# A change to a kernel

A Trainium2 kernel in raw Bass. Each change is traced through the code before it is run; then its result is given, and at the end why.

## The inputs

From the reference program:

~~~python
D_MODEL = 1024
BATCH = 1
SEQ = 1024
DEPTH = 2
DEC_BATCH = 8
DEC_SEQ = 1
PAST_LEN = 4096
PAGE_SIZE = 128
HEAD_DIM = 64
N_RET_HEADS = 4
N_MLSTM_HEADS = 4
N_GDN_HEADS = 4
N_NSA_HEADS = 4
D_RET = N_RET_HEADS * HEAD_DIM
D_MLSTM = N_MLSTM_HEADS * HEAD_DIM
D_GDN = N_GDN_HEADS * HEAD_DIM
D_NSA = N_NSA_HEADS * HEAD_DIM
D_MIX = D_RET + D_MLSTM + D_GDN + D_NSA
CHUNK = 64
GDN_CONV = 4
NSA_KV_ROWS = 6
NSA_CACHE_ROWS = 4
CMP_STRIDE = 16
CMP_LEN = 2 * CMP_STRIDE
SLC_BLOCK = 64
SLC_TOPK = 16
WINDOW = 512
Q_BLOCK = 128
T5_BUCKETS = 32
T5_MAX_DIST = 1024
ROPE_BASE = 10000.0
D_FF = 2816
FFN_CONV = 3
EPS = 1e-6
IN_WIDTHS = (D_RET, D_RET, D_RET, D_RET,
             D_MLSTM, D_MLSTM, D_MLSTM, N_MLSTM_HEADS, N_MLSTM_HEADS, D_MLSTM,
             3 * D_GDN, N_GDN_HEADS, N_GDN_HEADS, D_GDN,
             D_NSA, NSA_KV_ROWS * HEAD_DIM, 3 * N_NSA_HEADS)
D_IN = sum(IN_WIDTHS)
IN_SPLITS = tuple(int(s) for s in np.cumsum(IN_WIDTHS)[:-1])
~~~

The reference program's inputs, by name, type and shape:

~~~text
x_prompt: float32 [1, 1024, 1024]
x_sample: float32 [8, 1, 1024]
cache_nsa_kv: float32 [2, 320, 128, 4, 64]
cache_swa_kv: float32 [2, 8, 512, 2, 64]
state_ret: float32 [2, 8, 4, 64, 64]
state_mlstm_C: float32 [2, 8, 4, 64, 64]
state_mlstm_n: float32 [2, 8, 4, 64]
state_mlstm_m: float32 [2, 8, 4]
state_gdn: float32 [2, 8, 4, 64, 64]
state_gdn_conv: float32 [2, 8, 3, 768]
state_ffn_conv: float32 [2, 8, 2, 2816]
page_table: int32 [8, 32]
rel_bias: float32 [32, 4]
norm_pre_mix: float32 [2, 1024]
w_in: float32 [2, 1024, 3740]
mlstm_b_i: float32 [2, 4]
mlstm_b_f: float32 [2, 4]
gdn_conv_w: float32 [2, 4, 768]
gdn_A_log: float32 [2, 4]
gdn_dt_bias: float32 [2, 4]
nsa_cmp_pe: float32 [2, 32, 2, 64]
nsa_cmp_w: float32 [2, 2, 32, 64, 64]
ret_norm: float32 [2, 256]
mlstm_norm: float32 [2, 256]
gdn_norm: float32 [2, 256]
w_out: float32 [2, 1024, 1024]
norm_post_mix: float32 [2, 1024]
norm_pre_ffn: float32 [2, 1024]
w_ffn_gate: float32 [2, 1024, 2816]
w_ffn_up: float32 [2, 1024, 2816]
ffn_conv_w: float32 [2, 3, 2816]
w_ffn_down: float32 [2, 2816, 1024]
norm_post_ffn: float32 [2, 1024]
~~~

## The kernel

This version passes the check below. Parts that the changes do not touch are left out, as marked.

~~~python
import math
from contextlib import ExitStack
import numpy as np
import concourse.bass as bass
from concourse import mybir
F32 = mybir.dt.float32
F32R = mybir.dt.float32r
I32 = mybir.dt.int32
ALU = mybir.AluOpType
ACT = mybir.ActivationFunctionType
AX = mybir.AxisListType
ds = bass.ds
P = 128
D = 1024
KD = D // P
SEQ = 1024
NB = 8
DEPTH = 2
NT = SEQ // P
TT = NT + 1
TOK = SEQ + NB
ROWS = TT * P
XROWS = ROWS + 3 * P
PADROWS = 8
DIN = 3740
ZC = 374
NZ = DIN // ZC
# ... lines 28 to 31 left out
HD = 64
H = 4
NEG = -1.0e30
EPS = 1e-6
# ... lines 36 to 42 left out
NQ, NKV, NG = 3088, 3344, 3728
# ... lines 44 to 51 left out
class Loads:
    def __init__(self, eng, sem):
        self.eng, self.sem, self.n = eng, sem, 0
    def __call__(self, out, in_, slow=False):
        self.eng.dma_start(out, in_, allow_slow_non_contiguous=slow).then_inc(self.sem, 16)
        self.n += 16
    def all_in(self):
        self.eng.wait_ge(self.sem, self.n)
class Kit:
    def __init__(self, nc, ctx):
        self.nc, self.ctx = nc, ctx
        self.sems, self.stage_ctx, self.nums = {}, ExitStack(), set()
    def sem(self, name):
        if name not in self.sems:
            self.sems[name] = self.stage_ctx.enter_context(self.nc.semaphore(name))
            self.nums.add(self.sems[name].num)
        return self.sems[name]
    def next_stage(self):
        self.stage_ctx.close()
        self.sems, self.stage_ctx = {}, ExitStack()
    def clear(self, kept=None):
        if kept is not None:
            self.nc.gpsimd.sem_clear(kept)
        self.nc.gpsimd.sem_clear(range(min(self.nums), max(self.nums) + 1))
        self.nc.all_engine_barrier(sem_only=True)
def program(nc, io):
    with ExitStack() as ctx:
        kit = Kit(nc, ctx)
        S = kit.sem
        def sb(c, name, shape, dt=F32):
            return c.enter_context(nc.sbuf_tensor(name, shape, dt))
        ps = ctx.enter_context(nc.psum_tensor("ps", [P, 8, 512], F32))
        ident = sb(ctx, "ident", [P, P])
        mhalf = sb(ctx, "mhalf", [P, 16])
        zrow = sb(ctx, "zrow", [P, 1024])
        x_cur = nc.dram_tensor("x_cur", (XROWS, D), F32, kind="Internal").ap()
        z = nc.dram_tensor("z", (PADROWS + ROWS, DIN), F32, kind="Internal").ap()
        y_mix = nc.dram_tensor("y_mix", (XROWS, D), F32, kind="Internal").ap()
        wdist = nc.dram_tensor("wdist", (H, P, TWC), F32, kind="Internal").ap()
        f_all = nc.dram_tensor("f_all", (NF, P, TOK), F32, kind="Internal").ap()
        kept = ctx.enter_context(nc.semaphore("kept"))
        page_in = [ctx.enter_context(nc.semaphore(f"page_in{k}")) for k in range(NHALF)]
        tabs = SampleTables(nc, ctx)
        env = dict(locals())
        with nc.Block() as b:
            @b.vector
            def _(dve):
                link = Link(dve, S("v"))
                link(nc.vector.memset(zrow[:], 0.0))
                link(nc.vector.memset(mhalf[:], -0.5), S("zeroed"))
            @b.sync
            def _(sp):
# ... lines 104 to 108 left out
                for r in range(TOK, XROWS, P):
                    ld(x_cur[r:min(r + P, XROWS), :], zrow[0:min(P, XROWS - r), :])
# ... lines 111 to 114 left out
                ld.all_in()
        kit.clear()
        bias_tables(kit, env, io)
        kit.next_stage()
        sample_tables(kit, env, io, tabs)
        kit.next_stage()
        with nc.Fori(0, DEPTH) as l:
# ... lines 122 to 129 stand in the diff
                mixers(kit, env, io, l)
            with ExitStack() as c:
                h_hi = sb(c, "h2_hi", [P, KD, ROWS], F32R)
                h_lo = sb(c, "h2_lo", [P, KD, ROWS], F32R)
                project_out(kit, env, io, l, h_hi, h_lo)
                kit.next_stage()
                ffn_up(kit, env, io, l, h_hi, h_lo)
                kit.next_stage()
            ffn_down(kit, env, io, l)
            kit.next_stage()
        with nc.Block() as b:
            @b.sync
            def _(sp):
                st = Loads(sp, S("st"))
                st(io["y_prompt"][0], x_cur[0:SEQ, :])
                st(io["y_sample"][:, 0, :], x_cur[SEQ:TOK, :])
# ... lines 146 to 247 stand in the diff
                    if i + 2 < NZ:
                        load(i + 2)
                for q in range(2):
# ... lines 251 to 307 stand in the diff
    x_cur, y_mix = env["x_cur"], env["y_mix"]
    V, A = nc.vector, nc.scalar
    with ExitStack() as c:
        def sb(name, shape, dt=F32):
            return c.enter_context(nc.sbuf_tensor(name, shape, dt))
        raw = sb("po_raw", [P, 2, D])
        w_hi = sb("po_whi", [P, KD, D], F32R)
        w_lo = sb("po_wlo", [P, KD, D], F32R)
        yt = sb("po_y", [P, 3, D])
        xt = sb("po_x", [P, 3, D])
        y_hi = sb("po_yhi", [P, 2, KD, P], F32R)
        y_lo = sb("po_ylo", [P, 2, KD, P], F32R)
        xn = sb("po_xn", [P, 2, D])
        h = sb("po_h", [P, KD, P])
        gb = sb("po_gb", [P, D])
        gT = sb("po_gT", [P, KD])
        ss = sb("po_ss", [P, 6, TT])
        def two_banks(q):
            return ps[:, q:q + 2, :].rearrange("p a n -> p (a n)")
        def turned(q):
            return ps[:, q:q + 2, :].rearrange("p a (k n) -> p (a k) n", k=4)
        def cols(t):
            return slice(t * P, t * P + P)
        def stat(i, t):
            return ss[:, i, t:t + 1]
        with nc.Block(no_gpsimd_drain=True) as b:
            @b.sync
            def _(sp):
                def load_y(t):
                    if t >= 3:
                        sp.wait_ge(S("y_turned"), t - 2)
                    sp.dma_start(yt[:, t % 3], y_mix[rows(t), :]).then_inc(S(f"y_in{t % 3}"), 16)
                def load_x(t):
                    if t >= 3:
                        sp.wait_ge(S("x_normed"), t - 2)
                        sp.wait_ge(S(f"x_stored{t % 3}"), 16 * (t // 3))
                    sp.dma_start(xt[:, t % 3], x_cur[rows(t), :]).then_inc(S(f"x_in{t % 3}"), 16)
# ... lines 345 to 362 left out
                for t in range(TT):
# ... lines 364 to 366 left out
                    sp.dma_start(x_cur[rows(t), :], xt[:, t % 3]).then_inc(S(f"x_stored{t % 3}"), 16)
# ... lines 368 to 372 left out
            def _(pe):
# ... lines 374 to 380 left out
                def mix(t):
# ... lines 382 to 384 left out
                    for n in range(2):
                        out, half = ps[:, 2 * (t % 2) + n, :], slice(n * 512, n * 512 + 512)
# ... lines 387 to 393 left out
                def turn_x(t):
                    pe.wait_ge(S("x_normed"), t + 1)
                    if t:
                        pe.wait_ge(S("h_ready"), t)
# ... lines 398 to 409 left out
            def _(act):
                def w_high(k):
                    act.wait_ge(S(f"w_in{k % 2}"), 16 * (k // 2 + 1))
                    A.activation(w_hi[:, k], raw[:, k % 2], ACT.Copy).then_inc(S("w_high"), 1)
                def y_high(t):
# ... lines 415 to 417 left out
                    A.activation(y_hi[:, t % 2].rearrange("p k n -> p (k n)"), two_banks(6), ACT.Copy).then_inc(S("y_high"), 1)
                def y_square(t):
# ... lines 420 to 422 left out
                    A.activation(xn[:, t % 2], two_banks(2 * (t % 2)), ACT.Square, scale=1.0 / 32.0,
                                 accum_out=stat(0, t)).then_inc(S("y_squared"), 1)
                def x_square(t):
                    act.wait_ge(S("x2_ready"), t + 1)
                    A.activation(xn[:, t % 2], xt[:, t % 3], ACT.Square, scale=1.0 / 32.0,
                                 accum_out=stat(3, t)).then_inc(S("x_squared"), 1)
                def h_high(t):
                    act.wait_ge(S("h_ready"), t + 1)
                    A.activation(h_hi[:, :, cols(t)], h[:], ACT.Copy).then_inc(S("h_high"), 1)
# ... lines 432 to 445 left out
            def _(pool):
                for t in range(TT):
                    for j, (added, done) in enumerate((("y_eps", "y_rms"), ("x_eps", "x_rms"))):
                        pool.wait_ge(S(added), t + 1)
                        nc.gpsimd.tensor_tensor(stat(3 * j + 2, t), stat(3 * j + 1, t), mhalf[:, 0:1], ALU.pow).then_inc(S(done), 1)
# ... lines 451 to 474 left out
                def normed(t):
                    dve.wait_ge(S("x_rms"), t + 1)
                    dve.wait_ge(S("x2_ready"), t + 1)
                    V.tensor_scalar(xn[:, t % 2], xt[:, t % 3], stat(5, t), None, ALU.mult).then_inc(S("x_normed"), 1)
                def h_whole(t):
                    dve.wait_ge(S("x_turned"), t + 1)
                    if t:
                        dve.wait_ge(S("h_low"), t)
                    V.tensor_tensor(h[:], turned(4), gT[:].unsqueeze(2).to_broadcast([P, KD, P]), ALU.mult).then_inc(S("h_ready"), 1)
                def h_rest(t):
                    dve.wait_ge(S("h_high"), t + 1)
                    V.tensor_tensor(h_lo[:, :, cols(t)], h[:], h_hi[:, :, cols(t)].bitcast(F32), ALU.subtract).then_inc(S("h_low"), 1)
# ... lines 487 to 506 left out
    nc, S, ps, ident, f_all = kit.nc, kit.sem, env["ps"], env["ident"], env["f_all"]
    with ExitStack() as c:
        def sb(name, shape, dt=F32):
            return c.enter_context(nc.sbuf_tensor(name, shape, dt))
        side = sb("fu_side", [P, NF, 19])
        raw = [sb(f"fu_raw{q}", [P, 2, KD, P]) for q in range(2)]
        w_hi = [sb(f"fu_hi{q}", [P, 2, KD, P], F32R) for q in range(2)]
        w_lo = [sb(f"fu_lo{q}", [P, 2, KD, P], F32R) for q in range(2)]
# ... lines 515 to 519 left out
        NBK = 7
# ... lines 521 to 526 left out
        with nc.Block(no_gpsimd_drain=True) as b:
# ... lines 528 to 584 left out
                def high(f):
                    act.wait_ge(S(f"w_in{f % 2}"), 32 * (f // 2 + 1))
                    if f >= 2:
                        act.wait_ge(S("summed"), 6 * (f - 1))
                    nc.scalar.activation(w_hi[f % 2][:], raw[f % 2][:], ACT.Copy).then_inc(S("w_high"), 1)
# ... lines 590 to 610 left out
                def low(f):
                    dve.wait_ge(S("w_high"), f + 1)
                    nc.vector.tensor_tensor(w_lo[f % 2][:], raw[f % 2][:], w_hi[f % 2][:].bitcast(F32), ALU.subtract).then_inc(S("w_low"), 1)
# ... lines 614 to 639 left out
def ffn_down(kit, env, io, l):
    nc, S, ps, mhalf, x_cur, f_all = kit.nc, kit.sem, env["ps"], env["mhalf"], env["x_cur"], env["f_all"]
    V, A = nc.vector, nc.scalar
    G = 3
    PAIRS = NF // 2
    RING = 3
# ... lines 646 to 648 left out
        def sb(name, shape, dt=F32):
            return c.enter_context(nc.sbuf_tensor(name, shape, dt))
        raw = sb("fd_raw", [P, RING, 2, D])
        fr = sb("fd_f", [P, RING, 2, G * P])
        w_hi = sb("fd_whi", [P, 2, D], F32R)
        w_lo = sb("fd_wlo", [P, 2, D], F32R)
        f_hi = sb("fd_fhi", [P, 2, G * P], F32R)
        f_lo = sb("fd_flo", [P, 2, G * P], F32R)
        xt = sb("fd_x", [P, TT, D])
        y = sb("fd_y", [P, G, D])
        gb = sb("fd_gb", [P, D])
        junk = sb("fd_j", [P, D])
        ss = sb("fd_ss", [P, 3, TT])
# ... lines 662 to 674 left out
        with nc.Block(no_gpsimd_drain=True) as b:
# ... lines 676 to 730 left out
                def square(t):
                    act.wait_ge(S("y_taken"), t + 1)
                    if t:
                        act.wait_ge(S("y_squared"), t)
                    n = height(t)
                    A.activation(junk[0:n], y[0:n, t % G], ACT.Square, scale=1.0 / 32.0,
                                 accum_out=ss[0:n, 0, t:t + 1]).then_inc(S("y_squared"), 1)
# ... lines 738 to 745 left out
            def _(pool):
                for t in range(TT):
                    n = height(t)
                    pool.wait_ge(S("y_eps"), t + 1)
                    nc.gpsimd.tensor_tensor(ss[0:n, 2, t:t + 1], ss[0:n, 1, t:t + 1], mhalf[0:n, 0:1], ALU.pow).then_inc(S("y_rms"), 1)
# ... lines 751 to 791 left out
def recurrent_prompt(kit, env, io, l, states, beside):
    nc, S, ps, ident, mhalf = kit.nc, kit.sem, env["ps"], env["ident"], env["mhalf"]
    z, y_mix = env["z"], env["y_mix"]
    V, A, G_ = nc.vector, nc.scalar, nc.gpsimd
    W3 = 3 * H * HD
    LEV = 7
    IC, LF, G, MN, MX, AB, AB2, BC, GC, CC, EG, EGE, WE, BETA, BETAH, NEGG, TMP = range(17)
    with ExitStack() as c:
        def sb(name, shape):
            return c.enter_context(nc.sbuf_tensor(name, shape, F32))
# ... lines 802 to 817 left out
        gain = sb("r_gain", [P, NT, 3, 256])
# ... lines 819 to 836 left out
        with ExitStack() as c2:
            def sb2(name, shape):
                return c2.enter_context(nc.sbuf_tensor(name, shape, F32))
# ... lines 840 to 874 left out
                def _(pool):
                    link = Link(pool, S("p"))
                    pool.wait_ge(S("conv_in"), 16 * 5)
                    conv(link, 0)
# ... lines 879 to 895 left out
                def _(pe):
                    pe.wait_ge(S("lf_g"), 1)
                    nc.tensor.matmul(ps[:, 0, 0:64], upper[:], qa[:, LF:G + 1].rearrange("p a t h -> p (a t h)"), start=True, stop=True)
                    nc.tensor.matmul(ps[:, 0, 64:96], ones[:], qa[:, G].rearrange("p t h -> p (t h)"), start=True, stop=True).then_inc(S("sums"), 1)
# ... lines 900 to 928 left out
                    link(V.tensor_tensor(qa[:, WE], qa[:, EGE], qa[:, GC], ALU.subtract), S("cols"))
# ... lines 930 to 952 left out
        o3 = sb("r_o3", [P, 3, H, HD])
# ... lines 954 to 965 left out
            def _(dve):
                V.memset(vm[:], 1.0).then_inc(S("v"), 1)
        kit.clear()
        with nc.Fori(0, NT) as t:
# ... lines 970 to 994 left out
            with nc.Block(no_gpsimd_drain=True) as b:
# ... lines 996 to 1023 left out
                    def turn(n, src, signal):
                        for h in range(H):
                            m = nc.tensor.transpose(ps[0:HD, n, h * P:h * P + P], src[:, h, :], ident[:])
                        m.then_inc(signal, 1)
# ... lines 1028 to 1143 left out
                def _(dve):
# ... lines 1145 to 1252 left out
                    xn = xc[:, nxt, :].rearrange("p a n -> p (a n)")
# ... lines 1254 to 1268 left out
def sample_heads(ld, io, z, dst, a, groups, pitch=256):
# ... lines 1270 to 1274 left out
class PromptStates:
    def __init__(self, nc, ctx):
        def sb(name, shape):
            return ctx.enter_context(nc.sbuf_tensor(name, shape, F32))
# ... lines 1279 to 1282 left out
    def store(self, kit, io, l, sp):
        st = Loads(sp, kit.sem("prompt_states"))
# ... lines 1285 to 1290 left out
class SampleData:
    STATES = ("ret", "mlstm_C", "gdn")
    def __init__(self, nc, ctx):
        def sb(name, shape):
            return ctx.enter_context(nc.sbuf_tensor(name, shape, F32))
        R = H * NB
# ... lines 1297 to 1312 left out
    def load(self, io, z, l, ld):
        rz, mz, mo, taps, cw, gg, sc, par = self.rz, self.mz, self.mo, self.taps, self.cw, self.gg, self.sc, self.par
        gains, rope, nst, mst = self.gains, self.rope, self.nst, self.mst
        R = H * NB
# ... lines 1317 to 1341 left out
    def store(self, kit, io, y_mix, l, sp):
        st = Loads(sp, kit.sem("sample_states"))
# ... lines 1344 to 1351 left out
def recurrent_sample(kit, env, io, l, data, pd):
    nc, S, ps, ident, mhalf, kept = kit.nc, kit.sem, env["ps"], env["ident"], env["mhalf"], env["kept"]
    V, A = nc.vector, nc.scalar
    R = H * NB
# ... lines 1356 to 1361 left out
    with ExitStack() as c:
        def sb(name, shape):
            return c.enter_context(nc.sbuf_tensor(name, shape, F32))
# ... lines 1365 to 1372 left out
        scale = sb("d_scale", [P, 3])
# ... lines 1374 to 1379 left out
        o3 = sb("d_o", [R, 3, HD])
# ... lines 1381 to 1385 left out
        with nc.Block() as b:
            @b.sync
            def _(sp):
                for x in prompt_loads(kit, env, io, l, pd, sp):
                    x.all_in()
            @b.tensor
            def _(pe):
                def spread():
                    pe.wait_ge(S("rows"), 1)
                    pe.wait_ge(S("repT"), 1)
                    nc.tensor.matmul(ps[:, 7, :], rep[:], rows_in[:].rearrange("p a n -> p (a n)"), start=True, stop=True)
                    nc.tensor.matmul(ps[:, 3, 0:3], rep[:], scal[:], start=True, stop=True).then_inc(S("spread"), 1)
                def collect(i, bank):
                    nc.tensor.matmul(ps[0:R, bank, 0:HD], repT[:], part[:, i], start=True, stop=True).then_inc(S("collected"), 1)
                def past():
                    pe.wait_ge(S("g_past"), 1)
                    collect(0, 7)
# ... lines 1403 to 1411 stand in the diff
                    pe.wait_ge(S("m_out"), 1)
# ... lines 1413 to 1419 stand in the diff
                pool.wait_ge(S("g_squares"), 1)
                nc.gpsimd.tensor_tensor(cc(RR, 2), cc(SS, 2), mhalf[0:R, 0:2], ALU.pow).then_inc(S("g_r"), 1)
                pool.wait_ge(S("squares"), 1)
                nc.gpsimd.tensor_tensor(cc(RR3, 3), cc(SS3, 3), mhalf[0:R, 0:3], ALU.pow).then_inc(S("r_ready"), 1)
            @b.scalar
            def _(act):
                link = Link(act, S("a"))
                act.wait_ge(kept, data.loaded)
                for j, src in enumerate((rz[:, 3, :], mo[:], gg[:])):
                    link(A.activation(sg[:, j], src, ACT.Exp, scale=-1.0))
                link(A.activation(cc(EA), par[:, 3:4], ACT.Exp))
                link(A.activation(cc(BT), sc[:, 3:4], ACT.Exp, scale=-1.0), S("sig_exp"))
# ... lines 1432 to 1443 left out
            def _(dve):
# ... lines 1445 to 1501 left out
                link(V.tensor_scalar(rows_in[:, KG], xc[:, 1], cc(RR + 1), None, ALU.mult), S("rows"))
# ... lines 1503 to 1509 left out
                dve.wait_ge(S("spread"), 1)
# ... lines 1511 to 1518 left out
                link(V.scalar_tensor_tensor(ret[:].rearrange("p d e -> p (d e)"), ret[:].rearrange("p d e -> p (d e)"), scale[:, 0:1],
                                            tmp[:].rearrange("p d e -> p (d e)"), ALU.mult, ALU.add))
                dve.wait_ge(S("collected"), 1)
                link(V.tensor_tensor(delta[:], xc[:, 2], ps[0:R, 7, 0:HD], ALU.subtract))
                link(V.tensor_scalar(delta[:], delta[:], cc(BT), None, ALU.mult), S("delta"))
                dot(1, QR, ret, "r_out")
                dve.wait_ge(S("g_spread"), 1)
                outer(KG, ps[:, 3, 0:HD])
                link(V.tensor_tensor(gdn[:], gdn[:], tmp[:], ALU.add))
                dot(2, QG, gdn, "g_out")
# ... lines 1529 to 1542 stand in the diff
                link(V.tensor_tensor(sq[:], o3[:], o3[:], ALU.mult))
                link(V.tensor_reduce(cc(SS3, 3), sq[:], AX.X, ALU.add))
                link(V.tensor_scalar(cc(SS3, 3), cc(SS3, 3), 1.0 / HD, EPS, ALU.mult, ALU.add), S("squares"))
                link(V.tensor_tensor(gains[:, 0:3:2], gains[:, 0:3:2], sg[:, 0:3:2], ALU.mult))
                dve.wait_ge(S("r_ready"), 1)
                link(V.tensor_tensor(y[:], o3[:], cc(RR3, 3).unsqueeze(2).to_broadcast([R, 3, HD]), ALU.mult))
                link(V.tensor_tensor(y[:], y[:], gains[:], ALU.mult))
                prompt_turns_dve(kit, env, pd, dve, link)
        kit.clear(kept)
# ... lines 1552 to 1554 left out
def bias_tables(kit, env, io):
    nc, S, ps = kit.nc, kit.sem, env["ps"]
    V, A = nc.vector, nc.scalar
    with ExitStack() as c:
        def sb(name, shape):
            return c.enter_context(nc.sbuf_tensor(name, shape, F32))
# ... lines 1561 to 1566 left out
            def _(sp):
                ld = Loads(sp, S("ld"))
                ld(rel[0:32, :], io["rel_bias"])
                ld(oneh[:], io["c_onehot"])
                sp.wait_ge(S("rows_ready"), H)
                ld(env["wdist"].rearrange("h p n -> p h n"), rows_sb[:])
                ld.all_in()
            @b.vector
            def _(dve):
                link = Link(dve, S("v"))
                link(V.memset(relb[:], 1.0))
                dve.wait_ge(S("ld"), 32)
                link(V.tensor_copy(relb[0:32], bc(rel[0:32, :], H, [32, H, P])), S("rel_ready"))
                for h in range(H):
                    dve.wait_ge(S("looked_up"), h + 1)
                    link(V.tensor_copy(rows_sb[:, h, :].rearrange("p (a n) -> p a n", a=4), ps[:, 0:4, 0:TWC // 4]), S("rows_ready"))
# ... lines 1583 to 1593 left out
class PromptData:
    def __init__(self, nc, ctx, wb, peadd):
        def sb(name, shape):
            return ctx.enter_context(nc.sbuf_tensor(name, shape, F32))
        self.nc, self.wb, self.peadd = nc, wb, peadd
        self.kTs = sb("p_kTs", [HD, SEQ])
        self.kTw = sb("p_kTw", [HD, SEQ])
        self.qT = sb("p_qT", [HD, H, SEQ])
        self.kc = sb("p_kc", [P, 64])
        self.vc = sb("p_vc", [64, HD])
        self.zk = sb("p_zk", [P, NT, 384])
        self.ng = sb("p_ng", [P, NT, H, 3])
        self.T = sb("p_T", [P, H, SEQ])
        self.TW = sb("p_TW", [P, H, WIN + P])
        self.valid = sb("p_valid", [P, NT])
    def scratch(self, ctx):
# ... lines 1610 to 1618 stand in the diff
    S, z = kit.sem, env["z"]
# ... lines 1620 to 1632 stand in the diff
    for h in range(H):
        base = h * P * TWC + P - 1
        ld2(pd.T[:, h, :], bass.AP(wt, base, [[TWC - 1, P], [1, SEQ]]))
        ld2(pd.TW[:, h, :], bass.AP(wt, base + TL, [[TWC - 1, P], [1, WIN + P]]))
    ld2(pd.valid[:], io["c_valid"])
# ... lines 1638 to 1647 stand in the diff
                pe.wait_ge(S("p_read"), g - 2)
            for i in range(4):
                t = 4 * half + i
# ... lines 1651 to 1672 stand in the diff
    nc, S, ps = kit.nc, kit.sem, env["ps"]
    g = 0
    for kind in range(3 + H):
        for half in range(2):
# ... lines 1677 to 1701 stand in the diff
    kTs, kTw, qT, kc, vc, zk, ng, T, TW, valid = pd.kTs, pd.kTw, pd.qT, pd.kc, pd.vc, pd.zk, pd.ng, pd.T, pd.TW, pd.valid
    WT = WIN // P
    def span(t):
        nk = (t + 1) * P
        w0 = max(0, t - WT) * P
# ... lines 1707 to 1719 left out
    with ExitStack() as c:
        def sb(name, shape):
            return c.enter_context(nc.sbuf_tensor(name, shape, F32))
# ... lines 1723 to 1730 left out
        with nc.Block(no_gpsimd_drain=True) as b:
            @b.tensor
            def _(pe):
                def scores(t, h):
# ... lines 1735 to 1745 left out
                    nc.tensor.matmul(ps[:, 3, P:P + ncm], q, kc[0:HD, 0:ncm], start=True, stop=True).then_inc(S("scored"), 1)
# ... lines 1747 to 1754 left out
                def turn(t, i):
# ... lines 1756 to 1769 left out
                    m.then_inc(S("turned"), 1)
# ... lines 1771 to 1786 left out
            def _(dve):
                link = Link(dve, S("v"))
                def take(t, h):
                    nk, w0, nw, ncm = span(t)
                    dve.wait_ge(S("scored"), 4 * t + h + 1)
                    if t >= 2 and h == 0:
                        dve.wait_ge(S("turned"), first[t - 1])
# ... lines 1794 to 1802 left out
                def scale(t, h):
# ... lines 1804 to 1809 left out
                def copies(t, h):
                    bl = blocks(t)
                    for g in quarter(t, h):
                        i = g - first[t]
                        if i == len(bl):
                            dve.wait_ge(S("turned"), g + 1)
# ... lines 1816 to 1818 left out
                        elif g % 2 == 1:
                            dve.wait_ge(S("turned"), g + 1)
# ... lines 1821 to 1884 left out
NSLOT = 33
WSLOT = 5
NHALF = 7
class SampleTables:
    def __init__(self, nc, ctx):
        def sb(name, shape, dt=F32):
            return ctx.enter_context(nc.sbuf_tensor(name, shape, dt))
# ... lines 1892 to 1895 left out
        self.spread = sb("t_spread", [32, 32, 4])
        self.ones = sb("t_ones", [P, P])
        self.rows = sb("t_rows", [P, DEPTH, 2 * NB], I32)
def sample_tables(kit, env, io, tabs):
    nc, S, ps, ident = kit.nc, kit.sem, env["ps"], env["ident"]
    V = nc.vector
    with ExitStack() as c:
        def sb(name, shape, dt=F32):
            return c.enter_context(nc.sbuf_tensor(name, shape, dt))
# ... lines 1905 to 1920 left out
            def _(pool):
                nc.gpsimd.iota(part[:], [[0, 1]], base=0, channel_multiplier=1).then_inc(S("numbered"), 1)
# ... lines 1923 to 1954 left out
    nc, S, ps, ident, tabs = kit.nc, kit.sem, env["ps"], env["ident"], env["tabs"]
    z, y_mix, page_in = env["z"], env["y_mix"], env["page_in"]
    V, A, G_ = nc.vector, nc.scalar, nc.gpsimd
# ... lines 1958 to 1961 left out
        def sb(name, shape, dt=F32):
            return c.enter_context(nc.sbuf_tensor(name, shape, dt))
# ... lines 1964 to 1978 left out
        ss = sb("e_ss", [P, NB, NSLOT, H])
# ... lines 1980 to 2005 left out
        zq = flat_kT[0:NB, 3072:3724]
# ... lines 2007 to 2475 left out
        wb = c.enter_context(kit.nc.sbuf_tensor("c_wb", [P, 32, P], F32))
        peadd = c.enter_context(kit.nc.sbuf_tensor("c_peadd", [P, 1], F32))
        pd = PromptData(kit.nc, c, wb, peadd)
# ... lines 2479 to 2547 left out
    arrays, io = {}, {}
    for name, a in {**inputs, **constants()}.items():
        arrays[name] = np.ascontiguousarray(a)
        io[name] = nc.dram_tensor(name, a.shape, mybir.dt.from_np(np.asarray(a).dtype), kind="ExternalInput").ap()
    for name, shape in OUTS:
        io[name] = nc.dram_tensor(name, shape, F32, kind="ExternalOutput").ap()
# ... lines 2554 to 2556 left out
~~~

## The check

Each version is built for the chip and then run in the instruction-level simulator with its race detector on. The run must end, and the outputs must be finite and agree with the reference within bounds. A version can fail by a data race, a semaphore race, a deadlock, NaN or inf, wrong values, a read of memory that it has not written, or a refusal by the build. The simulator fills memory that was never written with NaN and refuses most reads of bytes that still belong to an earlier tile.

## Change 1, to the kernel above

~~~diff
--- before.py
+++ after.py
@@ -122,8 +122,6 @@
             with ExitStack() as c:
                 h_hi = sb(c, "h_hi", [P, KD, ROWS], F32R)
                 h_lo = sb(c, "h_lo", [P, KD, ROWS], F32R)
-                norm_to_hT(kit, env, io, l, "norm_pre_mix", h_hi, h_lo)
-                kit.next_stage()
                 project_in(kit, env, io, l, h_hi, h_lo)
             kit.next_stage()
             if io.get("mixers", True):
@@ -146,102 +144,52 @@
                 st.all_in()
 def rows(t, n=P):
     return ds(t * P, n)
-def norm_to_hT(kit, env, io, l, gain, h_hi, h_lo):
-    nc, S, ps, ident, mhalf, x_cur = kit.nc, kit.sem, env["ps"], env["ident"], env["mhalf"], env["x_cur"]
-    G = 3
-    with ExitStack() as c:
-        xt = c.enter_context(nc.sbuf_tensor("n_x", [P, 2, G, D], F32))
-        xn = c.enter_context(nc.sbuf_tensor("n_xn", [P, G, D], F32))
-        h = c.enter_context(nc.sbuf_tensor("n_h", [P, G, KD, P], F32))
-        junk = c.enter_context(nc.sbuf_tensor("n_junk", [P, D], F32))
-        gT = c.enter_context(nc.sbuf_tensor("n_g", [P, KD], F32))
-        ss = c.enter_context(nc.sbuf_tensor("n_ss", [P, 3, G], F32))
-        with nc.Block() as b:
-            @b.sync
-            def _(sp):
-                ld = Loads(sp, S("ld"))
-                ld(xt[:, 0], x_cur[0:G * P, :].rearrange("(g p) n -> p g n", p=P))
-                ld(gT[:], io[gain][ds(l, 1), :].rearrange("a (k p) -> p (a k)", p=P), slow=True)
-                ld.all_in()
-        kit.clear()
-        with nc.Fori(0, TT // G) as t:
-            def x_in(g):
-                return xt[:, ds(t % 2, 1), g, :].rearrange("p a n -> p (a n)")
-            with nc.Block(no_gpsimd_drain=True) as b:
-                @b.sync
-                def _(sp):
-                    ld = Loads(sp, S("next_x"))
-                    ld(xt[:, ds((t + 1) % 2, 1), :, :].rearrange("p a g n -> p (a g) n"),
-                       x_cur[ds((t + 1) * G * P, G * P), :].rearrange("(g p) n -> p g n", p=P))
-                    ld.all_in()
-                @b.scalar
-                def _(act):
-                    for g in range(G):
-                        if g:
-                            act.wait_ge(S("summed"), g)
-                        nc.scalar.activation(junk[:], x_in(g), ACT.Square,
-                                             scale=1.0 / 32.0, accum_out=ss[:, 0, g:g + 1]).then_inc(S("summed"), 1)
-                    for g in range(G):
-                        act.wait_ge(S("h_ready"), 2 * g + 2)
-                        nc.scalar.activation(h_hi[:, :, ds(t * G * P + g * P, P)], h[:, g], ACT.Copy).then_inc(S("hi_ready"), 1)
-                @b.gpsimd
-                def _(pool):
-                    pool.wait_ge(S("eps_added"), 1)
-                    nc.gpsimd.tensor_tensor(ss[:, 2, :], ss[:, 1, :], mhalf[:, 0:G], ALU.pow).then_inc(S("r_ready"), 1)
-                @b.vector
-                def _(dve):
-                    def low(g):
-                        dve.wait_ge(S("hi_ready"), g + 1)
-                        nc.vector.tensor_tensor(h_lo[:, :, ds(t * G * P + g * P, P)], h[:, g],
-                                                h_hi[:, :, ds(t * G * P + g * P, P)].bitcast(F32),
-                                                ALU.subtract).then_inc(S("lo_ready"), 1)
-                    dve.wait_ge(S("summed"), G)
-                    nc.vector.tensor_scalar(ss[:, 1, :], ss[:, 0, :], EPS, None, ALU.add).then_inc(S("eps_added"), 1)
-                    dve.wait_ge(S("r_ready"), 1)
-                    for g in range(G):
-                        nc.vector.tensor_scalar(xn[:, g], x_in(g), ss[:, 2, g:g + 1], None, ALU.mult).then_inc(S("normed"), 1)
-                    for g in range(G):
-                        for half in range(2):
-                            dve.wait_ge(S("turned"), 2 * g + half + 1)
-                            nc.vector.tensor_tensor(h[:, g, 4 * half:4 * half + 4, :],
-                                                    ps[:, 2 * g + half, :].rearrange("p (k n) -> p k n", k=4),
-                                                    gT[:, 4 * half:4 * half + 4].unsqueeze(2).to_broadcast([P, 4, P]),
-                                                    ALU.mult).then_inc(S("h_ready"), 1)
-                        if g:
-                            low(g - 1)
-                    low(G - 1)
-                @b.tensor
-                def _(pe):
-                    for g in range(G):
-                        pe.wait_ge(S("normed"), g + 1)
-                        for k in range(KD):
-                            m = nc.tensor.transpose(ps[:, 2 * g + k // 4, (k % 4) * P:(k % 4) * P + P],
-                                                    xn[:, g, k * P:k * P + P], ident[:])
-                            if k % 4 == 3:
-                                m.then_inc(S("turned"), 1)
-            kit.clear()
 def project_in(kit, env, io, l, h_hi, h_lo):
-    nc, S, ps, z = kit.nc, kit.sem, env["ps"], env["z"]
+    nc, S, ps, z, ident, mhalf, x_cur = kit.nc, kit.sem, env["ps"], env["z"], env["ident"], env["mhalf"], env["x_cur"]
+    V, A = nc.vector, nc.scalar
+    NBK = 6
     def z_wait(eng, n):
         eng.wait_ge(S("z_even") if n % 2 == 0 else S("z_odd"), n // 2 + 1)
     with ExitStack() as c:
-        raw = c.enter_context(nc.sbuf_tensor("zi_raw", [P, 2, KD, ZC], F32))
-        w_hi = c.enter_context(nc.sbuf_tensor("zi_whi", [P, 2, KD, ZC], F32R))
-        w_lo = c.enter_context(nc.sbuf_tensor("zi_wlo", [P, 2, KD, ZC], F32R))
-        zo = c.enter_context(nc.sbuf_tensor("zi_z", [P, 2, TT, ZC], F32))
+        def sb(name, shape, dt=F32):
+            return c.enter_context(nc.sbuf_tensor(name, shape, dt))
+        xt = sb("n_x", [P, 3, D])
+        xn = sb("n_xn", [P, 2, D])
+        h = sb("n_h", [P, KD, P])
+        gT = sb("n_g", [P, KD])
+        ss = sb("n_ss", [P, 3, TT])
+        raw = sb("zi_raw", [P, 2, KD, ZC])
+        w_hi = sb("zi_whi", [P, 2, KD, ZC], F32R)
+        w_lo = sb("zi_wlo", [P, 2, KD, ZC], F32R)
+        zo = sb("zi_z", [P, 2, TT, ZC])
+        def cols(t):
+            return slice(t * P, t * P + P)
+        def stat(i, t):
+            return ss[:, i, t:t + 1]
         with nc.Block(no_gpsimd_drain=True) as b:
             @b.sync
             def _(sp):
+                def load_x(t):
+                    if t >= 3:
+                        sp.wait_ge(S("x_normed"), t - 2)
+                    sp.dma_start(xt[:, t % 3], x_cur[rows(t), :]).then_inc(S(f"x_in{t % 3}"), 16)
                 def load(i):
                     if i >= 2:
                         sp.wait_ge(S("lo_ready"), KD * (i - 1))
                     sp.dma_start(raw[:, i % 2], io["w_in"][ds(l, 1), :, i * ZC:i * ZC + ZC]
                                  .rearrange("a (k p) n -> p (a k) n", p=P)).then_inc(S(f"w_in{i % 2}"), 16)
+                load_x(0)
                 load(0)
+                load_x(1)
+                sp.dma_start(gT[:], io["norm_pre_mix"][ds(l, 1), :].rearrange("a (k p) -> p (a k)", p=P),
+                             allow_slow_non_contiguous=True).then_inc(S("gain_in"), 16)
+                load_x(2)
                 load(1)
                 for i in range(NZ):
                     for t in range(TT):
                         n = i * TT + t
+                        if i == 0 and t + 3 < TT:
+                            load_x(t + 3)
                         z_wait(sp, n)
                         sp.dma_start(z[PADROWS + t * P:PADROWS + t * P + P, i * ZC:i * ZC + ZC],
                                      zo[:, i % 2, t]).then_inc(S(f"z_stored{i % 2}"), 16)
@@ -251,57 +199,128 @@
                     sp.wait_ge(S(f"z_stored{q}"), 16 * TT * (NZ // 2))
             @b.tensor
             def _(pe):
+                def turn(t):
+                    pe.wait_ge(S("x_normed"), t + 1)
+                    if t:
+                        pe.wait_ge(S("h_ready"), t)
+                    for k in range(KD):
+                        m = nc.tensor.transpose(ps[:, 6 + k // 4, (k % 4) * P:(k % 4) * P + P], xn[:, t % 2, k * P:k * P + P], ident[:])
+                    m.then_inc(S("turned"), 1)
+                turn(0)
                 for i in range(NZ):
                     for t in range(TT):
                         n = i * TT + t
-                        if n >= 8:
-                            z_wait(pe, n - 8)
+                        if i == 0:
+                            if t + 1 < TT:
+                                turn(t + 1)
+                            pe.wait_ge(S("h_low"), t + 1)
+                        if n >= NBK:
+                            z_wait(pe, n - NBK)
                         for k in range(KD):
                             if t == 0:
                                 pe.wait_ge(S("lo_ready"), KD * i + k + 1)
-                            rows_hi, rows_lo = h_hi[:, k, t * P:t * P + P], h_lo[:, k, t * P:t * P + P]
-                            nc.tensor.matmul(ps[:, n % 8, 0:ZC], rows_hi, w_hi[:, i % 2, k], start=(k == 0), stop=False)
-                            nc.tensor.matmul(ps[:, n % 8, 0:ZC], rows_hi, w_lo[:, i % 2, k], start=False, stop=False)
-                            m = nc.tensor.matmul(ps[:, n % 8, 0:ZC], rows_lo, w_hi[:, i % 2, k], start=False, stop=(k == KD - 1))
+                            rows_hi, rows_lo = h_hi[:, k, cols(t)], h_lo[:, k, cols(t)]
+                            out = ps[:, n % NBK, 0:ZC]
+                            nc.tensor.matmul(out, rows_hi, w_hi[:, i % 2, k], start=(k == 0), stop=False)
+                            nc.tensor.matmul(out, rows_hi, w_lo[:, i % 2, k], start=False, stop=False)
+                            m = nc.tensor.matmul(out, rows_lo, w_hi[:, i % 2, k], start=False, stop=(k == KD - 1))
                         m.then_inc(S("z_summed"), 1)
+            @b.gpsimd
+            def _(pool):
+                for t in range(TT):
+                    pool.wait_ge(S("eps_added"), t + 1)
+                    nc.gpsimd.tensor_tensor(stat(2, t), stat(1, t), mhalf[:, 0:1], ALU.pow).then_inc(S("rms"), 1)
             @b.scalar
             def _(act):
+                def square(t):
+                    act.wait_ge(S(f"x_in{t % 3}"), 16 * (t // 3 + 1))
+                    if t >= 2:
+                        act.wait_ge(S("turned"), t - 1)
+                    A.activation(xn[:, t % 2], xt[:, t % 3], ACT.Square, scale=1.0 / 32.0, accum_out=stat(0, t)).then_inc(S("squared"), 1)
+                def h_high(t):
+                    act.wait_ge(S("h_ready"), t + 1)
+                    A.activation(h_hi[:, :, cols(t)], h[:], ACT.Copy).then_inc(S("h_high"), 1)
                 def high(i, k):
                     if k == 0:
                         act.wait_ge(S(f"w_in{i % 2}"), 16 * (i // 2 + 1))
                         if i >= 2:
                             act.wait_ge(S("z_summed"), TT * (i - 1))
-                    nc.scalar.activation(w_hi[:, i % 2, k], raw[:, i % 2, k], ACT.Copy).then_inc(S("hi_ready"), 1)
+                    A.activation(w_hi[:, i % 2, k], raw[:, i % 2, k], ACT.Copy).then_inc(S("hi_ready"), 1)
+                def chunk(i, t):
+                    n = i * TT + t
+                    if n % 2 == 0:
+                        if i >= 2 and t < 2:
+                            act.wait_ge(S(f"z_stored{i % 2}"), 16 * TT * (i // 2))
+                        act.wait_ge(S("z_summed"), n + 1)
+                        A.activation(zo[:, i % 2, t], ps[:, n % NBK, 0:ZC], ACT.Copy).then_inc(S("z_even"), 1)
+                    if t < KD and i + 1 < NZ:
+                        high(i + 1, t)
+                square(0)
+                square(1)
                 for k in range(KD):
                     high(0, k)
-                for i in range(NZ):
+                for t in range(TT):
+                    if t >= 2:
+                        chunk(0, t - 2)
+                    h_high(t)
+                    if t + 2 < TT:
+                        square(t + 2)
+                for t in range(TT - 2, TT):
+                    chunk(0, t)
+                for i in range(1, NZ):
                     for t in range(TT):
-                        n = i * TT + t
-                        if n % 2 == 0:
-                            if i >= 2 and t < 2:
-                                act.wait_ge(S(f"z_stored{i % 2}"), 16 * TT * (i // 2))
-                            act.wait_ge(S("z_summed"), n + 1)
-                            nc.scalar.activation(zo[:, i % 2, t], ps[:, n % 8, 0:ZC], ACT.Copy).then_inc(S("z_even"), 1)
-                        if t < KD and i + 1 < NZ:
-                            high(i + 1, t)
+                        chunk(i, t)
             @b.vector
             def _(dve):
+                def eps(t):
+                    dve.wait_ge(S("squared"), t + 1)
+                    V.tensor_scalar(stat(1, t), stat(0, t), EPS, None, ALU.add).then_inc(S("eps_added"), 1)
+                def normed(t):
+                    dve.wait_ge(S("rms"), t + 1)
+                    V.tensor_scalar(xn[:, t % 2], xt[:, t % 3], stat(2, t), None, ALU.mult).then_inc(S("x_normed"), 1)
+                def h_whole(t):
+                    dve.wait_ge(S("turned"), t + 1)
+                    if t:
+                        dve.wait_ge(S("h_low"), t)
+                    V.tensor_tensor(h[:], ps[:, 6:8, :].rearrange("p a (k n) -> p (a k) n", k=4),
+                                    gT[:].unsqueeze(2).to_broadcast([P, KD, P]), ALU.mult).then_inc(S("h_ready"), 1)
+                def h_rest(t):
+                    dve.wait_ge(S("h_high"), t + 1)
+                    V.tensor_tensor(h_lo[:, :, cols(t)], h[:], h_hi[:, :, cols(t)].bitcast(F32), ALU.subtract).then_inc(S("h_low"), 1)
                 def low(i, k):
                     dve.wait_ge(S("hi_ready"), KD * i + k + 1)
-                    nc.vector.tensor_tensor(w_lo[:, i % 2, k], raw[:, i % 2, k], w_hi[:, i % 2, k].bitcast(F32),
-                                            ALU.subtract).then_inc(S("lo_ready"), 1)
+                    V.tensor_tensor(w_lo[:, i % 2, k], raw[:, i % 2, k], w_hi[:, i % 2, k].bitcast(F32),
+                                    ALU.subtract).then_inc(S("lo_ready"), 1)
+                def chunk(i, t):
+                    n = i * TT + t
+                    if n % 2 == 1:
+                        if i >= 2 and t < 2:
+                            dve.wait_ge(S(f"z_stored{i % 2}"), 16 * TT * (i // 2))
+                        dve.wait_ge(S("z_summed"), n + 1)
+                        V.tensor_copy(zo[:, i % 2, t], ps[:, n % NBK, 0:ZC]).then_inc(S("z_odd"), 1)
+                    if t < KD and i + 1 < NZ:
+                        low(i + 1, t)
+                eps(0)
+                normed(0)
+                eps(1)
+                normed(1)
+                dve.wait_ge(S("gain_in"), 16)
                 for k in range(KD):
                     low(0, k)
-                for i in range(NZ):
+                for t in range(TT):
+                    if t >= 2:
+                        chunk(0, t - 2)
+                    h_whole(t)
+                    if t + 2 < TT:
+                        eps(t + 2)
+                    h_rest(t)
+                    if t + 2 < TT:
+                        normed(t + 2)
+                for t in range(TT - 2, TT):
+                    chunk(0, t)
+                for i in range(1, NZ):
                     for t in range(TT):
-                        n = i * TT + t
-                        if n % 2 == 1:
-                            if i >= 2 and t < 2:
-                                dve.wait_ge(S(f"z_stored{i % 2}"), 16 * TT * (i // 2))
-                            dve.wait_ge(S("z_summed"), n + 1)
-                            nc.vector.tensor_copy(zo[:, i % 2, t], ps[:, n % 8, 0:ZC]).then_inc(S("z_odd"), 1)
-                        if t < KD and i + 1 < NZ:
-                            low(i + 1, t)
+                        chunk(i, t)
         kit.clear()
 def project_out(kit, env, io, l, h_hi, h_lo):
     nc, S, ps, ident, mhalf = kit.nc, kit.sem, env["ps"], env["ident"], env["mhalf"]
@@ -1403,9 +1422,10 @@
                 def innovation():
                     pe.wait_ge(S("delta"), 1)
                     nc.tensor.matmul(ps[:, 3, 0:HD], rep[:], delta[:], start=True, stop=True).then_inc(S("g_spread"), 1)
-                def outputs():
+                def first_output():
                     pe.wait_ge(S("r_out"), 1)
                     collect(1, 7)
+                def outputs():
                     pe.wait_ge(S("g_out"), 1)
                     collect(2, 3)
                     pe.wait_ge(S("r_read"), 1)
@@ -1413,7 +1433,7 @@
                     collect(3, 7)
                 pe.wait_ge(S("rep"), 1)
                 nc.tensor.transpose(ps[:, 3, 0:R], rep[:], ident[0:R, 0:R]).then_inc(S("rep_turned"), 1)
-                prompt_turns_pe(kit, env, pd, pe, {6: spread, 9: past, 12: innovation, -1: outputs})
+                prompt_turns_pe(kit, env, pd, pe, {7: spread, 10: past, 13: innovation, -1: first_output, -2: outputs})
             @b.gpsimd
             def _(pool):
                 nc.gpsimd.memset(pd.wb[:], 0.0).then_inc(S("wb_zero"), 1)
@@ -1529,14 +1549,16 @@
                 outer(KM, every[:, VM])
                 link(V.scalar_tensor_tensor(ml[:].rearrange("p d e -> p (d e)"), ml[:].rearrange("p d e -> p (d e)"), scale[:, 1:2],
                                             tmp[:].rearrange("p d e -> p (d e)"), ALU.mult, ALU.add))
+                dve.wait_ge(S("collected"), 2)
+                link(V.tensor_copy(o3[:, 0], ps[0:R, 7, 0:HD]), S("r_read"))
                 dot(3, QM, ml, "m_out")
                 link(V.scalar_tensor_tensor(nst[:], nst[:], scal[:, 1:2], rows_in[:, KM], ALU.mult, ALU.add))
                 link(V.tensor_tensor_reduce(t4[:, 0], mz[:, 0], nst[:], 1.0, 0.0, ALU.mult, ALU.add, cc(DEN)))
                 link(V.scalar_tensor_tensor(cc(DEN), cc(DEN), -1.0, cc(DEN), ALU.mult, ALU.max))
                 link(V.tensor_tensor(cc(DEN), cc(DEN), cc(EM), ALU.max))
                 link(V.reciprocal(cc(DEN), cc(DEN)))
+                prompt_keys_dve(kit, env, pd, dve, link)
                 dve.wait_ge(S("collected"), 3)
-                link(V.tensor_copy(o3[:, 0], ps[0:R, 7, 0:HD]), S("r_read"))
                 link(V.tensor_copy(o3[:, 2], ps[0:R, 3, 0:HD]))
                 dve.wait_ge(S("collected"), 4)
                 link(V.scalar_tensor_tensor(o3[:, 1], ps[0:R, 7, 0:HD], cc(DEN), sg[:, 1], ALU.mult, ALU.mult))
@@ -1610,9 +1632,8 @@
         def sb(name, shape):
             return ctx.enter_context(self.nc.sbuf_tensor(name, shape, F32))
         self.zq = sb("p_zq", [P, NT, 256])
-        self.cT = sb("p_cT", [P, SEQ])
+        self.cT = sb("p_cT", [P, SEQ + 32])
         self.pe_in = sb("cw_pe", [32, P])
-        self.peT = sb("cw_peT", [P, 32])
 CW, CC = SEQ, SEQ + 640
 NC = SEQ // 16 - 1
 def prompt_loads(kit, env, io, l, pd, sp):
@@ -1620,13 +1641,13 @@
     zr = z[PADROWS:PADROWS + SEQ, :]
     ld = Loads(sp, S("p_ld"))
     ld(pd.zk[:], zr[:, NKV:NKV + 384].rearrange("(t p) n -> p t n", p=P))
-    ld(pd.zq[:], zr[:, NQ:NQ + 256].rearrange("(t p) n -> p t n", p=P))
     pin = Loads(sp, S("pe_in"))
     pin(pd.pe_in[:], io["nsa_cmp_pe"][ds(l, 1)].rearrange("a j c d -> (a j) (c d)"))
     sp.wait_ge(S("wb_zero"), 1)
     lw = Loads(sp, S("wb_in"))
     for cc in range(2):
         lw(pd.wb[cc * HD:cc * HD + HD, :, cc * HD:cc * HD + HD], io["nsa_cmp_w"][ds(l, 1), cc].rearrange("a j d e -> d (a j) e"))
+    ld(pd.zq[:], zr[:, NQ:NQ + 256].rearrange("(t p) n -> p t n", p=P))
     ld2 = Loads(sp, S("p_ld2"))
     ld2(pd.ng[:].rearrange("p t h b -> p t (h b)"), zr[:, NG:NG + 12].rearrange("(t p) n -> p t n", p=P))
     wt = env["wdist"].tensor
@@ -1638,10 +1659,13 @@
     return (ld, pin, lw, ld2)
 def prompt_turns_pe(kit, env, pd, pe, between):
     nc, S, ps, ident = kit.nc, kit.sem, env["ps"], env["ident"]
-    pe.wait_ge(S("p_ld"), 32)
+    pe.wait_ge(S("p_ld"), 16)
     g = 0
     for kind in range(3 + H):
         for half in range(2):
+            if g == 6:
+                pe.wait_ge(S("pe_in"), 16)
+                nc.tensor.transpose(ps[:, 5, 0:32], pd.pe_in[:], ident[0:32, 0:32]).then_inc(S("pe_turned"), 1)
             if g in between:
                 between[g]()
             if g >= 3:
@@ -1651,22 +1675,21 @@
                 if kind == 0:
                     m = nc.tensor.transpose(ps[:, g % 3, i * P:i * P + P], pd.zk[:, t, 0:P], ident[:])
                 else:
+                    if kind == 3 and i == 0:
+                        pe.wait_ge(S("p_ld"), 32)
                     src = pd.zk[:, t, P:P + HD] if kind == 1 else pd.zk[:, t, 256:256 + HD] if kind == 2 else \
                         pd.zq[:, t, (kind - 3) * HD:(kind - 2) * HD]
                     m = nc.tensor.transpose(ps[0:HD, g % 3, i * P:i * P + P], src, ident[:])
             m.then_inc(S("p_turned"), 1)
             g += 1
     between[-1]()
-    pe.wait_ge(S("pe_in"), 16)
-    nc.tensor.transpose(ps[:, 5, 0:32], pd.pe_in[:], ident[0:32, 0:32]).then_inc(S("pe_turned"), 1)
     pe.wait_ge(S("peT"), 1)
     pe.wait_ge(S("wb_in"), 32)
     for j in range(32):
-        nc.tensor.matmul(ps[:, 6, 0:1], pd.wb[:, j, :], pd.peT[:, j:j + 1], start=(j == 0), stop=(j == 31))
-    for j in range(32):
-        m = nc.tensor.matmul(ps[:, 4, 0:NC], pd.wb[:, j, :], pd.cT[:, j:j + 16 * (NC - 1) + 1:16],
+        m = nc.tensor.matmul(ps[:, 4, 0:NC + 2], pd.wb[:, j, :], pd.cT[:, j:j + 16 * (NC + 1) + 1:16],
                              start=(j == 0), stop=(j == 31))
     m.then_inc(S("compressed"), 1)
+    between[-2]()
     pe.wait_ge(S("kc"), 1)
     nc.tensor.transpose(ps[0:64, 5, 0:P], pd.kc[:], ident[:]).then_inc(S("vc_turned"), 1)
 def prompt_turns_act(kit, env, pd, act):
@@ -1677,25 +1700,29 @@
             cols = slice(512 * half, 512 * half + 512)
             dst, n = (pd.cT[:, cols], P) if kind == 0 else (pd.kTs[:, cols], HD) if kind == 1 else \
                 (pd.kTw[:, cols], HD) if kind == 2 else (pd.qT[:, kind - 3, cols], HD)
+            if g == 6:
+                act.wait_ge(S("pe_turned"), 1)
+                nc.scalar.activation(pd.cT[:, SEQ:SEQ + 32], ps[:, 5, 0:32], ACT.Copy).then_inc(S("peT"), 1)
             act.wait_ge(S("p_turned"), g + 1)
             nc.scalar.activation(dst, ps[0:n, g % 3, :], ACT.Copy, scale=0.125 if kind >= 3 else 1.0).then_inc(S("p_read"), 1)
             g += 1
-    act.wait_ge(S("pe_turned"), 1)
-    nc.scalar.activation(pd.peT[:], ps[:, 5, 0:32], ACT.Copy).then_inc(S("peT"), 1)
     act.wait_ge(S("p_ld2"), 16 * 10)
     nc.scalar.activation(pd.ng[:], pd.ng[:], ACT.Exp, scale=-1.0).then_inc(S("ng_exp"), 1)
 def prompt_turns_dve(kit, env, pd, dve, link):
     nc, S, ps = kit.nc, kit.sem, env["ps"]
     V = nc.vector
-    link(V.memset(pd.kc[:], 0.0))
-    dve.wait_ge(S("compressed"), 1)
-    link(V.tensor_copy(pd.peadd[:], ps[:, 6, 0:1]))
-    link(V.tensor_scalar(pd.kc[:, 0:NC], ps[:, 4, 0:NC], pd.peadd[:, 0:1], None, ALU.add), S("kc"))
     dve.wait_ge(S("ng_exp"), 1)
     link(V.tensor_scalar(pd.ng[:], pd.ng[:], 1.0, None, ALU.add))
     link(V.reciprocal(pd.ng[:], pd.ng[:]))
     dve.wait_ge(S("vc_turned"), 1)
     link(V.tensor_copy(pd.vc[:], ps[0:64, 5, HD:P]))
+def prompt_keys_dve(kit, env, pd, dve, link):
+    S, ps = kit.sem, env["ps"]
+    V = kit.nc.vector
+    dve.wait_ge(S("compressed"), 1)
+    link(V.memset(pd.kc[:], 0.0))
+    link(V.tensor_copy(pd.peadd[:], ps[:, 4, NC + 1:NC + 2]))
+    link(V.tensor_scalar(pd.kc[:, 0:NC], ps[:, 4, 0:NC], pd.peadd[:, 0:1], None, ALU.add), S("kc"))
 def nsa_prompt(kit, env, io, l, pd, data, states):
     nc, S, ps, ident, y_mix = kit.nc, kit.sem, env["ps"], env["ident"], env["y_mix"]
     V, A = nc.vector, nc.scalar
~~~

### Trace

1. The diff, hunk by hunk.
 - `program`: `norm_to_hT` and one `next_stage` go.
 - `project_in`: it gains the norm with buffers `n_x` (3 slots), `n_xn` (2), `n_h`, `n_g`, `n_ss`. Turns use banks 6-7 and matmuls banks 0-5 (`NBK = 6`). New semaphores are x_in0..2, gain_in, squared, eps_added, rms, x_normed, turned, h_ready, h_high and h_low.
 - `recurrent_sample` PE: `outputs` is split into -1 and -2, and the other keys go to 7, 10, 13.
 - `recurrent_sample` DVE: o3[:, 0] is copied after `collected` 2, and `prompt_keys_dve` is inserted.
 - `scratch`: cT grows to SEQ + 32 and peT goes.
 - `prompt_loads`: the zq load moves behind the wb loads.
 - `prompt_turns_pe`: `p_ld` is waited at 16 and later at 32, the pe turn sits at g == 6, and the compression matmul has NC + 2 columns in bank 4.
 - `prompt_turns_act`: pe goes to cT[:, 1024:1056].
 - DVE: the kc code moves into `prompt_keys_dve`.

2. Space. The new buffers are 12288 + 8192 + 4096 + 32 + 108 = 24716 bytes. With raw, w_hi, w_lo (3 × 23936) and zo (26928) the stage holds 123452 beside h_hi/h_lo. `project_out`, beside equally large h2_hi/h2_lo, holds 131320 in its printed buffers, and the same persistent tensors are live. The new stage is the smaller, so it fits.

3. Does the x ring overwrite a live slot? `load_x(3)` waits `x_normed` 1, so normed(0) has read slot 0, and square(0) precedes it through squared, eps_added and rms. `load_x(8)` waits `x_normed` 6, which is normed(5), slot 2. Each x_in semaphore has one load in flight, because the next one waits for a normed that followed the earlier arrival. Closed.

4. Can the merged pipeline deadlock? PE does turn(0), turn(1), then matmul 0 after `h_low` 1. ACT at t=0 does h_high(0), then square(2) on `turned` 1. DVE at t=0 does h_whole(0), eps(2), h_rest(0), normed(2). PE at t=1 needs `x_normed` 3 for turn(2), which normed(2) gives.
 At t=2 ACT runs chunk(0,0) and then square(4). `load_x(4)` stands behind sp's `z_wait(0)`, which that chunk has just satisfied. At t=3 square(5) needs load_x(5) behind `z_wait(1)`; DVE's chunk(0,1) precedes its h_whole(3) and its copy needs only `z_summed` 2. In the last trip, square(8) at t=6 needs load_x(8) after z_wait(4), and chunk(0,4) comes first. The order has no cycle.

5. Are h, xn and banks 6-7 guarded? h_whole(t) waits `h_low` t, and h_rest(t-1) waited h_high, so both readers of h are done. square(t) waits `turned` t-1, so turn(t-2) has read its xn slot. turn(t) waits `h_ready` t, so banks 6-7 have been read. Matmul n waits for copy n-6; n=6 waits for chunk 0. `gain_in` is waited before the first h_whole. Every DVE pair through memory passes via Pool or ACT with a wait. All hold.

6. Does the widened compression read stay in cT and meet written bytes? NC = 63, so the slice at j is j : j+1025 : 16, giving 65 columns. At j=31 the last index is 1055, inside 1056. Column 64 reads 1024+j, the pe column; column 63 mixes tokens and pe and is not used. ACT writes 1024:1056 before incrementing `peT`, and PE waits `peT`. peadd takes column NC+1 = 64. The values are right.

7. Bank 5 and the g == 6 order. PE issues the pe turn and `pe_turned` before turn 6. ACT has consumed groups 0-5, waits `pe_turned`, writes, then reads group 6. From ACT, PE's turn 6 needs only `p_read` 4. The later vc turn into bank 5 follows `peT`. No cycle there.

8. Sample outputs. After g = 13 PE runs first_output: `r_out`, then collect(1,7). Bank 7's earlier value was read for delta, which innovation waited for. DVE takes `collected` 2 and signals `r_read`, then m_out, then waits `compressed`. PE reaches `compressed` before -2, so that wait can end. outputs then waits g_out, r_read and m_out, all earlier on DVE. Bank 3 was read by `outer(KG, ps[:, 3, 0:HD])` before g_out. `kc` comes before DVE's `collected` 3. This part is sound.

9. Who raises `p_ld`, and does 16 mean zk? `ld = Loads(sp, S("p_ld"))` gives each load `.then_inc(self.sem, 16)`. The first is zk; then come pin, `sp.wait_ge(S("wb_zero"), 1)`, two wb loads and now `ld(pd.zq[:], ...)` on the same semaphore. Formerly PE waited 32, the total of both, so no mixture could mislead it. Now `pe.wait_ge(S("p_ld"), 16)` is followed by transposes of `pd.zk`.

10. Does anything make zk land before zq is issued? The only wait between them on sp is `wb_zero`, raised by Pool's opening memset, which has no tie to zk. pin and the wb loads are issued without a wait for arrival. So both can be in flight. The Trainium skill, on the DMA page, says the 16 is posted as separate increments by engines that finish independently, that completion is not FIFO per issuing queue, and that two DMAs in flight on one semaphore can satisfy a threshold before the first has landed. For instance 12 increments from zk and 4 from zq give 16 with zk incomplete. The distance between the issues does not order them.

11. Does a later wait rescue it? `p_ld` 32 is waited only at kind 3, after kinds 0, 1 and 2 have read zk. That wait is the full sum and is sound for zq. `pe_in` 16 has one load, `wb_in` 32 both, `p_ld2` 160 all ten. Only the 16 is ambiguous.

12. Weighing. The merged norm, the ring, the banks and the compression columns close. The open fault is the wait for `p_ld` at 16, which increments of zk or of zq can meet because nothing orders zq's issue after zk's arrival. It is in the program on every schedule for a race detector, while stale zk data would depend on timing. The forecast is a report of a semaphore race on `p_ld`.

Verdict before the run: it fails with a semaphore race (chance of passing: 14 in 100).

### Result

The version failed with a semaphore race.

~~~text
SemaphoreRace: PE (I-4905) waits for semaphore $215 p_ld >= 16, which can be met by SP (I-4868) (incremented it to 16) and also by SP (I-4885) (incremented it to 32): on hardware the wait may pass after either.
~~~

## Trying a fix

Steps 9 and 10 found it. On p_ld, the PE wait for 16 (I-4905) can be met by SP I-4868, which matches the zk load, or by the increments of I-4885, which matches the moved zq load. The zk wait needs a semaphore that no other load raises while it stands.

~~~diff
--- before.py
+++ after.py
@@ -1648,5 +1648,5 @@
     for cc in range(2):
         lw(pd.wb[cc * HD:cc * HD + HD, :, cc * HD:cc * HD + HD], io["nsa_cmp_w"][ds(l, 1), cc].rearrange("a j d e -> d (a j) e"))
-    ld(pd.zq[:], zr[:, NQ:NQ + 256].rearrange("(t p) n -> p t n", p=P))
+    pin(pd.zq[:], zr[:, NQ:NQ + 256].rearrange("(t p) n -> p t n", p=P))
     ld2 = Loads(sp, S("p_ld2"))
     ld2(pd.ng[:].rearrange("p t h b -> p t (h b)"), zr[:, NG:NG + 12].rearrange("(t p) n -> p t n", p=P))
@@ -1665,5 +1665,5 @@
         for half in range(2):
             if g == 6:
-                pe.wait_ge(S("pe_in"), 16)
+                pe.wait_ge(S("pe_in"), 32)
                 nc.tensor.transpose(ps[:, 5, 0:32], pd.pe_in[:], ident[0:32, 0:32]).then_inc(S("pe_turned"), 1)
             if g in between:
@@ -1676,6 +1676,4 @@
                     m = nc.tensor.transpose(ps[:, g % 3, i * P:i * P + P], pd.zk[:, t, 0:P], ident[:])
                 else:
-                    if kind == 3 and i == 0:
-                        pe.wait_ge(S("p_ld"), 32)
                     src = pd.zk[:, t, P:P + HD] if kind == 1 else pd.zk[:, t, 256:256 + HD] if kind == 2 else \
                         pd.zq[:, t, (kind - 3) * HD:(kind - 2) * HD]
~~~

p_ld now counts zk alone. pe_in counts the pe load and zq, and its only PE wait asks for the full 32 at g == 6, the start of kind 3, before either is read. SP issues both without needing PE, so no cycle arises; all_in still covers them. No semaphore or byte is added. What remains is a fault hidden in the merged norm or the left-out lines, which the trace makes unlikely. Chance of passing: 86 in 100.

The patched version passed the check.

The patched version passed, which confirms that both remaining waits are sound in the simulator; it was not run on a chip. The patch cures the fault: `p_ld` counts zk alone, and `pe_in` is waited only at its full sum. The pe turn at g == 6 now also waits for zq. A wait on SP for zk's arrival before the zq load would mend it too, at the cost of holding back the later loads.

## Why change 1 failed

The deciding rule is in the Trainium skill's DMA page: engines post their increments independently, and two loads in flight on one semaphore can pass a threshold early. Before the change, PE's wait for 32 was the full sum of both loads, so it could not be met early. The page reports stale data on trn2 from such sharing, so PE could read stale zk on a chip too; this kernel was not run on one.

The trace in hindsight. The forecast was right, by the right cause: steps 9 and 10 decided it, with step 11 showing that the later wait for 32 comes after the zk reads. Step 5 is false in "Every DVE pair through memory passes via Pool or ACT with a wait": `h_rest(t-1)` reads `h` and `h_whole(t)` overwrites it, and that pair is ordered by DVE's own `dve.wait_ge(S("h_low"), t)`. Step 11's "waited only at kind 3" holds for PE alone: SP's closing `x.all_in()` also waits for `p_ld` at 32, which does not hold PE back. The sums of 24716, 123452 and 131320 bytes and the 65 columns recount correctly. Step 8 took the signals of `dot` from its arguments, its body being left out. The patched version keeps the norm pipeline, the cT tail and the split outputs, so it settles those doubts for the check.

To carry over. When a wait for the total of several loads on one semaphore is split into a partial wait, check that the later load's increments are ordered after the partial wait, or after the increments which that wait counts, or give the loads separate semaphores; otherwise the partial count can come from either.
